# A change to a kernel

A Trainium2 kernel in Tile. Each change is traced through the code before it is run; then its result is given, and at the end why.

## The inputs

From the reference program:

~~~python
D_MODEL = 1024
BATCH = 1
SEQ = 1024
DEPTH = 1
DEC_BATCH = 1
DEC_SEQ = 64
PAST_LEN = 512
CHUNK = 64
Q_BLOCK = 128
NORM_EPS = 1e-6
SSM_D_INNER = 2 * D_MODEL
SSM_HEAD_DIM = 64
SSM_HEADS = SSM_D_INNER // SSM_HEAD_DIM
SSM_GROUPS = 4
SSM_HEADS_PER_GROUP = SSM_HEADS // SSM_GROUPS
SSM_D_STATE = 128
SSM_CONV = 4
SSM_CONV_DIM = SSM_D_INNER + 2 * SSM_GROUPS * SSM_D_STATE
DT_MIN = 1e-3
DT_MAX = 1e-1
ATT_HEADS = 8
ATT_HEAD_DIM = 64
ATT_QK_WIDTH = 2 * ATT_HEADS * ATT_HEAD_DIM
ATT_V_WIDTH = ATT_HEADS * 2 * ATT_HEAD_DIM
ROPE_THETA = 500000.0
ROT_DIM = ATT_HEAD_DIM // 4
D_FF = 2816
FFN_CONV = 3
IN_SIZES = (SSM_D_INNER, SSM_CONV_DIM, SSM_HEADS, ATT_QK_WIDTH, ATT_QK_WIDTH, ATT_V_WIDTH, D_MODEL, D_MODEL)
IN_WIDTH = sum(IN_SIZES)
kernel_name = "hybrid_ssd_diffattn_convffn_stream_step"
~~~

The reference program's inputs, by name, type and shape:

~~~text
x_prompt: float32 [1, 1024, 1024]
x_sample: float32 [1, 64, 1024]
cache_k: float32 [1, 1, 512, 16, 64]
cache_v: float32 [1, 1, 512, 8, 128]
state_ssm: float32 [1, 1, 32, 64, 128]
state_ssm_conv: float32 [1, 1, 3, 3072]
state_ffn_conv: float32 [1, 1, 2, 2816]
norm_mix_w: float32 [1, 1024]
w_in: float32 [1, 1024, 10272]
ssm_conv_w: float32 [1, 4, 3072]
ssm_conv_b: float32 [1, 3072]
ssm_dt_bias: float32 [1, 32]
ssm_a_log: float32 [1, 32]
ssm_d: float32 [1, 32]
ssm_norm_w: float32 [1, 2048]
q_norm_w: float32 [1, 64]
k_norm_w: float32 [1, 64]
lambda_q1: float32 [1, 64]
lambda_k1: float32 [1, 64]
lambda_q2: float32 [1, 64]
lambda_k2: float32 [1, 64]
subln_w: float32 [1, 128]
w_branch_ssm: float32 [1, 2048, 1024]
w_branch_attn: float32 [1, 1024, 1024]
w_out: float32 [1, 1024, 1024]
norm_ffn_w: float32 [1, 1024]
w_up: float32 [1, 1024, 5632]
ffn_conv_w: float32 [1, 3, 2816]
ffn_conv_b: float32 [1, 2816]
w_down: float32 [1, 2816, 1024]
~~~

## The kernel

This version passes the check below. Parts that the changes do not touch are left out, as marked.

~~~python
import math
from itertools import chain
from contextlib import ExitStack
import concourse.bass as bass
import concourse.tile as tile
from concourse import mybir
from concourse._compat import with_exitstack
F32 = mybir.dt.float32
R32 = mybir.dt.float32r
AF = mybir.ActivationFunctionType
ALU = mybir.AluOpType
AX = mybir.AxisListType
PSUM = bass.MemoryType.PSUM
DRAM = bass.MemoryType.DRAM
P = 128
D = 1024
KT = D // P
TP, TS = 1024, 64
T = TP + TS
PAST = 512
WIDE = ((0, 384), (384, 384), (768, 320))
EPS = 1e-6
LAMBDA_INIT = 0.8 - 0.6 * math.exp(0.0)
NEG = -1.0e30
DFF = 2816
FT = DFF // P
HALF = T // 2
NORM = (128, 256, 256, 256, 192)
LN_EXP = "natural_log_exp_and_others"
DOWN = (4, 4, 4, 4, 3, 3)
FPADW = 2 + TP + 2 + TS
FCONVW = FPADW - 2
CONV_TILES = 24
B_Q, B_K, B_V, B_Z, B_X, B_G = 0, 8, 16, 20, 36, 60
WMAX = 4 * (256 + 16)
ATT_ORDER = (7, 0, 6, 1, 5, 2, 8, 4, 3)
BG = 4
LAG = 2
QR = 10
QSQ = 1
BF = 3
GATE_AT = 2
UPB = 5
NXR = 4
NSQ = 3
QUICK = 400
AT = 4
AHEAD_IN = 100
AHEAD = 100
ZR = 3
ATT_STEPS = 1.9
SCAN_STEPS = 2.5
SPLIT = 5
BRANCH_AT = 9
def group(g):
    return 16 + g, 20 + g, *range(4 * g, 4 * g + 4)
ORDER = (("z", range(4)), ("c", group(0)), ("g", range(15, -1, -1)), ("c", group(1)), ("c", group(2)),
         ("z", range(4, 8)), ("c", group(3)), ("z", range(8, 16)))
O_MIX, O_FFN, O_CW, O_CB, O_SN, O_D = 0, 8, 16, 112, 136, 152
O_QN, O_KN, O_FW, O_FB, O_CS = 168, 176, 184, 250, 272
O_FS, O_DTB, O_AL, O_SUB, O_LAM = 344, 388, 420, 452, 580
N_PRM = 836
@with_exitstack
def hybrid_layer(ctx: ExitStack, tc: tile.TileContext, xT, prm, cst, rope, wvd, win, wbs, wba, wout, wup, wdn,
                 ckT, cv, st0, yT, kT, v, ssm, conv, ffn):
    nc = tc.nc
    V, S, G, PE = nc.vector, nc.scalar, nc.gpsimd, nc.tensor
    act = S.activation
    load = nc.sync.dma_start
    dram = ctx.enter_context(tc.tile_pool(name="dram", bufs=1, space=DRAM))
    cp = ctx.enter_context(tc.tile_pool(name="cp", bufs=1))
    def scratch(name, shape, dt=F32):
        return dram.tile(shape, dt, name=name, tag=name)
# ... lines 74 to 81 left out
    par = cp.tile([P, N_PRM], F32, name="par")
    con = cp.tile([P, 4 * P], F32, name="con")
    ident, ones, tri, blk = (con[:, i * P : (i + 1) * P] for i in range(4))
    eps_t = cp.tile([P, 1], F32, name="eps_t")
    V.memset(eps_t, EPS)
    def col(o):
        return par[:, o : o + 1]
    pm = ctx.enter_context(tc.tile_pool(name="pm", bufs=2, space=PSUM))
    more, at_bank = None, 0
    def acc(w):
        nonlocal at_bank
        at_bank = (at_bank + 1) % 5
        pool, tag = (more, "mx") if more is not None and at_bank < 3 else (pm, "mm")
        t = pool.tile([P, 512], F32, name=tag, tag=tag)
        return t[:, :w]
    wp = tc.alloc_tile_pool(name="wp", bufs=1, side="right")
    xn_pool = tc.alloc_tile_pool(name="xn", bufs=1, side="right")
    xn_hi = xn_pool.tile([P, KT, T], R32, name="xn_hi")
    xn_lo = xn_pool.tile([P, KT, T], R32, name="xn_lo")
    extra, turn, ahead, quick = None, 0, AHEAD_IN, QUICK
    def weights(block, k, m, pool=None):
        nonlocal turn
        if pool is None:
            turn = (turn + 1) % 3
        p, b = (pool, 1) if pool is not None else (extra, 1) if extra is not None and turn == 0 else (wp, 2)
        w = p.tile([P, WMAX], F32, name="w_f", tag="w_f", bufs=b)
        hi = p.tile([P, WMAX], R32, name="w_hi", tag="w_hi", bufs=b)
        lo = p.tile([P, WMAX], R32, name="w_lo", tag="w_lo", bufs=b)
        w, hi, lo = (t[:, : k * m].rearrange("p (k m) -> p k m", k=k) for t in (w, hi, lo))
        with tc.high_priority(ahead):
            load(out=w, in_=block.rearrange("p (k m) -> p k m", k=k))
            S.copy(hi, w)
            V.tensor_tensor(out=lo, in0=w, in1=hi, op=ALU.subtract)
        return hi, lo
    def product(ps, terms):
        n = len(terms)
        for i, (a_hi, a_lo, b_hi, b_lo) in enumerate(terms):
            PE.matmul(ps, a_hi, b_hi, start=i == 0, stop=False)
            PE.matmul(ps, a_hi, b_lo, start=False, stop=False)
            PE.matmul(ps, a_lo, b_hi, start=False, stop=i == n - 1)
    def project(block, evac):
        w_hi, w_lo = weights(block, KT, P)
        for c, w in WIDE:
            ps = acc(w)
            product(ps, [(w_hi[:, k], w_lo[:, k], xn_hi[:, k, c : c + w], xn_lo[:, k, c : c + w]) for k in range(KT)])
            with tc.high_priority(quick or ahead):
                evac(ps, c, w)
            yield
    def branch(stage, pair, src, wts, g0, add, out):
        def octet():
            return [br.tile([P, 8, HALF], R32, name=n, tag=n, bufs=2) for n in ("b_hi", "b_lo")]
        def bring(c, k, hi, lo):
            if stage is None:
                for u, t in enumerate((hi, lo)):
                    load(out=t[:, k].bitcast(F32), in_=src[D * u + P * k : D * u + P * (k + 1), c : c + HALF])
                return
            for a in (0, HALF // 2):
                q = slice(a, a + HALF // 2)
                t = stage()
                load(out=t, in_=src[P * k : P * (k + 1), c + a : c + a + HALF // 2])
                S.copy(hi[:, k, q], t)
                V.tensor_tensor(out=lo[:, k, q], in0=t, in1=hi[:, k, q], op=ALU.subtract)
        parts = [octet(), None]
        for k in range(8):
            bring(0, k, *parts[0])
        for x, c in enumerate((0, HALF)):
            hi, lo = parts[x]
            if x == 0:
                parts[1] = octet()
            for m in range(KT):
                r = slice(P * m, P * (m + 1))
                two = pair()
                gt, at = two[:, :HALF], two[:, HALF:T]
                first = load(out=gt, in_=g_sc[g0 + P * m : g0 + P * (m + 1), c : c + HALF])
                if add is not None:
                    load(out=at, in_=add[r, c : c + HALF])
                w_hi, w_lo = weights(wts[m], KT, P)
                if x == 0 and m >= LAG:
                    with tc.issue_after(first.ins):
                        for k in range(8 * (m - LAG) // (8 - LAG), 8 * (m - LAG + 1) // (8 - LAG)):
                            bring(HALF, k, *parts[1])
                for a in (0, HALF // 2):
                    q = slice(a, a + HALF // 2)
                    ps = acc(HALF // 2)
                    product(ps, [(w_hi[:, k], w_lo[:, k], hi[:, k, q], lo[:, k, q]) for k in range(KT)])
                    with tc.high_priority(ahead):
                        V.scalar_tensor_tensor(gt[:, q], gt[:, q], 1.0, ps, ALU.add, ALU.mult)
                if add is not None:
                    V.tensor_tensor(out=gt, in0=gt, in1=at, op=ALU.add)
                out(m, c, gt)
                yield
    def store(dst):
        return lambda m, c, t: load(out=dst[P * m : P * (m + 1), c : c + HALF], in_=t)
    def run(gen):
        for _ in gen:
            pass
    def rstd_of(pool, out, mean, w, tag, scale=1.0, top=384):
        t = [pool.tile([P, top], F32, name=f"{tag}{i}", tag=f"{tag}{i}") for i in range(2)]
        u, r = (x[: out.shape[0], :w] for x in t)
        act(u, mean, AF.Ln, bias=eps_t[: out.shape[0]], scale=scale)
        act(r, u, AF.Exp, scale=-0.5)
        V.tensor_scalar(u, mean, -0.5 * scale, -0.5 * EPS, ALU.mult, ALU.add)
        V.tensor_tensor(out=u, in0=u, in1=r, op=ALU.mult)
        V.tensor_tensor(out=u, in0=u, in1=r, op=ALU.mult)
        V.scalar_tensor_tensor(out, u, 1.5, r, ALU.add, ALU.mult)
    dq = tc.alloc_tile_pool(name="dq", bufs=1)
    dt_tok, dtw, nacum, decs = (dq.tile([P, 9, 32], F32, name=n) for n in ("dt_tok", "dtw", "nacum", "decs"))
    conv_o = dq.tile([P, CONV_TILES, 6], F32, name="conv_o")
    s1 = ExitStack()
    ps1 = s1.enter_context(tc.tile_pool(name="ps1", bufs=1, space=PSUM))
    more = s1.enter_context(tc.tile_pool(name="psx", bufs=3, space=PSUM))
    def stat(w):
        t = ps1.tile([P, 512], F32, name="st", tag="st", bufs=3)
        return t[:, :w]
    st = tc.alloc_tile_pool(name="st", bufs=1, side="right")
    extra = tc.alloc_tile_pool(name="wx1", bufs=1, side="right")
    first = tc.alloc_tile_pool(name="wx0", bufs=1, side="right")
    with tc.tile_pool(name="nx", bufs=1) as nx:
        S.preload_act_table_set(LN_EXP)
        c = 0
        for x, w in enumerate(NORM):
            xc = nx.tile([P, KT, max(NORM)], F32, name="xc", tag="xc", bufs=3)
            ps = stat(w)
            for k in range(KT):
                load(out=xc[:, k, :w], in_=xT[:, k, c : c + w])
                if x == 0 and k == 3:
                    load(out=con, in_=cst)
            if x == 0:
                load(out=par, in_=prm)
            for k in range(KT):
                sq = nx.tile([P, max(NORM)], F32, name="nsq", tag="nsq", bufs=NSQ)
                if k % 2:
                    (G if x else V).tensor_tensor(out=sq[:, :w], in0=xc[:, k, :w], in1=xc[:, k, :w], op=ALU.mult)
                else:
                    act(sq[:, :w], xc[:, k, :w], AF.Square)
                PE.matmul(ps, ones, sq[:, :w], start=k == 0, stop=k == KT - 1)
            rs = nx.tile([P, max(NORM)], F32, name="nrs", tag="nrs", bufs=2)
            rstd_of(nx, rs[:, :w], ps, w, "nn", 1.0 / D, max(NORM))
            for k in range(KT):
                xr = nx.tile([P, max(NORM)], F32, name="nxr", tag="nxr", bufs=NXR)
                (G if k % 3 == 2 else V).tensor_tensor(out=xr[:, :w], in0=xc[:, k, :w], in1=rs[:, :w], op=ALU.mult)
                act(xn_hi[:, k, c : c + w], xr[:, :w], AF.Copy, scale=col(O_MIX + k))
                V.scalar_tensor_tensor(xn_lo[:, k, c : c + w], xr[:, :w], col(O_MIX + k), xn_hi[:, k, c : c + w], ALU.mult, ALU.subtract)
            c += w
    def staged(name):
        return st.tile([P, 384], F32, name=name, tag="zr", bufs=ZR)
    def values(f, dt=None, pools=(None, None)):
        m = 256 if dt is None else 272
        w2 = [weights(win[B_V + 2 * f - 4 + u] if dt is None else wvd[2 * f + u], 4, m, pools[u]) for u in range(2)]
        for i in range(9):
            n = min(P, T - i * P)
            ps = acc(m)[:n]
            product(ps, [(xn_hi[:, k, P * i : P * i + n], xn_lo[:, k, P * i : P * i + n],
                          w2[k // 4][0][:, k % 4], w2[k // 4][1][:, k % 4]) for k in range(KT)])
            vo = staged("vo")[:, :256]
            with tc.high_priority(quick or ahead):
                S.copy(vo[:n], ps[:, :256])
                if dt is not None:
                    V.tensor_tensor(out=dt[:n, i, 16 * f : 16 * f + 16], in0=ps[:, 256:],
                                    in1=par[:n, O_DTB + 16 * f : O_DTB + 16 * f + 16], op=ALU.add)
            load(out=v[P * i : P * i + n, 256 * f : 256 * (f + 1)], in_=vo[:n])
            yield
    V.memset(dtw[TS:, 8], 0.0)
    two = [values(0, dtw), values(1, dtw, (extra, first))]
    for _ in range(9):
        for u in two:
            next(u)
    quick = None
    first.release()
    with tc.tile_pool(name="qk", bufs=1) as qk:
        rp = qk.tile([P, 2, T], F32, name="rp")
        load(out=rp, in_=rope)
        wq8 = qk.tile([P, 8], F32, name="wq8")
        V.tensor_scalar_mul(wq8, par[:, O_QN : O_QN + 8], 0.125)
        def row(name, w=T):
            t = qk.tile([P, T], F32, name=name, tag="qr", bufs=QR)
            return t[:, :w]
        def split_out(src, j, n, to):
            hi = qk.tile([P, T], R32, name="qh", tag="qh", bufs=2)[:, :n]
            lo = qk.tile([P, T], R32, name="ql", tag="ql", bufs=2)[:, :n]
            S.copy(hi, src)
            V.tensor_tensor(out=lo, in0=src, in1=hi, op=ALU.subtract)
            for u, t in enumerate((hi, lo)):
                load(out=to[D * u + P * j : D * u + P * (j + 1), :], in_=t.bitcast(F32))
        def heads(blk0, wcol, to, plain):
            ss = row("ss")
            rows = [row("qr") for _ in range(KT)]
            def block(j):
                r = rows[j]
                def evac(ps, c, w):
                    S.copy(r[:, c : c + w], ps)
                    if j == 0:
                        act(ss[:, c : c + w], ps, AF.Square)
                    else:
                        sq = qk.tile([P, 384], F32, name="qsq", tag="qsq", bufs=QSQ)
                        act(sq[:, :w], ps, AF.Square)
                        V.tensor_tensor(out=ss[:, c : c + w], in0=ss[:, c : c + w], in1=sq[:, :w], op=ALU.add)
                return project(win[blk0 + j], evac)
            tiles = [block(j) for j in range(KT)]
            run(chain(*tiles))
            rs = qk.tile([P, T], F32, name="qrs", tag="qrs")
            for c, w in WIDE:
                ps = stat(w)
                PE.matmul(ps, blk, ss[:, c : c + w], start=True, stop=True)
                rstd_of(qk, rs[:, c : c + w], ps, w, "qn", 1.0 / 64)
            def finish(j):
                if plain is not None:
                    load(out=plain[P * j : P * (j + 1), :], in_=rows[j])
                split_out(rows[j], j, T, to)
            for j in range(2, KT):
                V.scalar_tensor_tensor(rows[j], rows[j], wcol(j), rs, ALU.mult, ALU.mult)
                finish(j)
            for j in range(2):
                V.scalar_tensor_tensor(rows[j], rows[j], wcol(j), rs, ALU.mult, ALU.mult)
            for c in (0, T // 2):
                cs = slice(c, c + T // 2)
                t1 = qk.tile([P, T // 2], F32, name="t1", tag="t1")
                t2 = qk.tile([P, T // 2], F32, name="t2", tag="t2")
                x1, x2, co, si = rows[0][:, cs], rows[1][:, cs], rp[:, 0, cs], rp[:, 1, cs]
                V.tensor_tensor(out=t1, in0=x2, in1=si, op=ALU.mult)
                V.tensor_tensor(out=t2, in0=x1, in1=si, op=ALU.mult)
                V.tensor_tensor(out=x1, in0=x1, in1=co, op=ALU.mult)
                V.tensor_tensor(out=x1, in0=x1, in1=t1, op=ALU.subtract)
                V.tensor_tensor(out=x2, in0=x2, in1=co, op=ALU.mult)
                V.tensor_tensor(out=x2, in0=x2, in1=t2, op=ALU.add)
            for j in range(2):
                finish(j)
        def steps():
            small = lambda n: qk.tile([P, 9, 32], F32, name=n, tag=n)
            da, e, t, t2 = (small(n) for n in ("da", "de", "dt", "dt2"))
            u = dtw
            act(e, u, AF.Abs)
            act(e, e, AF.Exp, scale=-1.0)
            V.tensor_scalar_add(t, e, 2.0)
            V.reciprocal(t, t)
            V.tensor_tensor(out=t, in0=t, in1=e, op=ALU.mult)
            V.tensor_tensor(out=t2, in0=t, in1=t, op=ALU.mult)
            V.tensor_scalar(e, t2, 1.0 / 17, None, ALU.mult)
            for n in (15, 13, 11, 9, 7, 5, 3):
                V.scalar_tensor_tensor(e, e, 1.0 / n, t2, ALU.add, ALU.mult)
            V.scalar_tensor_tensor(e, e, 1.0, t, ALU.add, ALU.mult)
            V.tensor_scalar_max(u, u, 0.0)
            V.scalar_tensor_tensor(dt_tok, e, 2.0, u, ALU.mult, ALU.add)
            an = qk.tile([P, 32], F32, name="an")
            act(an, par[:, O_AL : O_AL + 32], AF.Exp)
            V.scalar_tensor_tensor(da, dt_tok, -1.0, an.unsqueeze(1).to_broadcast([P, 9, 32]), ALU.mult, ALU.mult)
            V.memset(da[TS:, 8, :], 0.0)
            flat = lambda x: x.rearrange("p a b -> p (a b)")
            pa = stat(288)
            PE.matmul(pa, tri, flat(da), start=True, stop=True)
            V.tensor_scalar(flat(nacum), pa, -1.0, None, ALU.mult)
            pl = stat(288)
            PE.matmul(pl, ones, flat(da), start=True, stop=True)
            act(flat(decs), pl, AF.Exp)
            V.tensor_tensor(out=flat(dtw), in0=pl, in1=flat(nacum), op=ALU.add)
            act(dtw, dtw, AF.Exp)
            V.tensor_tensor(out=dtw, in0=dtw, in1=dt_tok, op=ALU.mult)
            af, ef = row("af")[:32], row("ef")[:32]
            for c, w in WIDE:
                pf = stat(512)
                for i in range(c // P, -(-(c + w) // P)):
                    n = min(P, T - i * P)
                    PE.matmul(pf[:32, i * P - c : i * P - c + n], da[:n, i], tri[:n, :n], start=True, stop=True)
                V.tensor_copy(af[:, c : c + w], pf[:32, :w])
                act(ef[:, c : c + w], pf[:32, :w], AF.Exp)
            load(out=a_sc, in_=af)
            load(out=e_sc, in_=ef)
        steps()
        heads(B_Q, lambda j: wq8[:, j : j + 1], q_st, None)
        run(values(2))
        run(values(3))
        for j in range(KT):
            ck = row("ck", PAST)
            load(out=ck, in_=ckT[P * j : P * (j + 1), :])
            split_out(ck, j, PAST, c_st)
        heads(B_K, lambda j: col(O_KN + j), k_st, kT)
    s1.close()
    more = None
    ahead = AHEAD
    extra.release()
    extra = None
    cv_pool = tc.alloc_tile_pool(name="cv", bufs=1, side="right")
    def gate_tiles(tiles):
        for j in tiles:
            def evac(ps, c, w):
                gt = staged("gt")[:, :w]
                act(gt, ps, AF.Tanh, scale=0.5)
                load(out=g_sc[P * j : P * (j + 1), c : c + w], in_=gt)
            yield from project(win[B_G + j], evac)
    def z_tiles(tiles):
        for j in tiles:
            def evac(ps, c, w):
                zr = staged("zr")[:, :w]
                S.copy(zr, ps)
                load(out=z_sc[P * j : P * (j + 1), c : c + w], in_=zr)
            yield from project(win[B_Z + j], evac)
    def conv_tiles(tiles):
        for f in tiles:
            tail = None
            def evac(ps, c, w):
                nonlocal tail
                n = min(w, TP - c)
                pre = cv_pool.tile([P, 387], F32, name="pre", tag="pre", bufs=2)
                cc = cv_pool.tile([P, 384], F32, name="cc", tag="cc", bufs=3)
                if tail is None:
                    G.memset(pre[:, 0:3], 0.0)
                else:
                    G.tensor_copy(pre[:, 0:3], tail)
                S.copy(pre[:, 3 : 3 + n], ps[:, :n])
                tail, m = pre[:, n : n + 3], w
                if n < w:
                    m = w + 3
                    G.tensor_copy(pre[:, n + 3 : n + 6], par[:, O_CS + 3 * f : O_CS + 3 * f + 3])
                    S.copy(pre[:, n + 6 : w + 6], ps[:, n:])
                    G.tensor_copy(conv_o[:, f, 0:3], tail)
                    G.tensor_copy(conv_o[:, f, 3:6], pre[:, w + 3 : w + 6])
                cw = lambda i: col(O_CW + 4 * f + i)
                act(cc[:, :m], pre[:, :m], AF.Identity, bias=col(O_CB + f), scale=cw(0))
                for i in range(1, 4):
                    V.scalar_tensor_tensor(cc[:, :m], pre[:, i : i + m], cw(i), cc[:, :m], ALU.mult, ALU.add)
                load(out=x_sc[P * f : P * (f + 1), c : c + n], in_=cc[:, :n])
                if n < w:
                    load(out=x_sc[P * f : P * (f + 1), c + n : c + w], in_=cc[:, n + 3 : m])
            yield from project(win[B_X + f], evac)
    def stream():
        for kind, which in ORDER:
            yield from {"c": conv_tiles, "z": z_tiles, "g": gate_tiles}[kind](which)
    filler, spare = stream(), 0.0
    def fill(rate):
        nonlocal spare
        spare += rate
        while spare >= 1:
            next(filler, None)
            spare -= 1
    with tc.tile_pool(name="at", bufs=1) as at, tc.tile_pool(name="psa", bufs=1, space=PSUM) as pa:
        lam = at.tile([P, 4], F32, name="lam")
        lt = at.tile([P, 512], F32, name="lt", tag="a_t", bufs=AT)[:, :64]
        wsub = at.tile([P, P], F32, name="wsub")
        V.tensor_scalar_mul(wsub, par[:, O_SUB : O_SUB + P], 1.0 - LAMBDA_INIT)
        for i in range(2):
            a = O_LAM + 128 * i
            V.tensor_tensor(out=lt, in0=par[:, a : a + 64], in1=par[:, a + 64 : a + 128], op=ALU.mult)
            V.reduce_sum(lam[:, i : i + 1], lt, axis=AX.X)
            act(lam[:, i : i + 1], lam[:, i : i + 1], AF.Exp)
        nlam = at.tile([P, 1], F32, name="nlam")
        V.tensor_tensor(out=nlam, in0=lam[:, 1:2], in1=lam[:, 0:1], op=ALU.subtract)
        V.tensor_scalar_add(nlam, nlam, -LAMBDA_INIT)
        def head_tiles(h):
            def fetch(name, n, b, parts):
                t = at.tile([P, n], R32, name=name, tag=name, bufs=b)
                for lo, src in parts:
                    load(out=t[lo : lo + src.shape[0]].bitcast(F32), in_=src)
                return t
            by_head = lambda d: [d.rearrange("(x h) t -> h x t", h=16)[2 * h + c] for c in range(2)]
            q, k, ck = by_head(q_st), by_head(k_st), by_head(c_st)
# ... lines 437 to 441 left out
            v_t = at.tile([P, 9, P], F32, name="v_t", tag="v_t", bufs=2)
            load(out=v_t[:, :8], in_=v[0:TP, P * h : P * (h + 1)].rearrange("(a p) e -> p a e", p=P))
            load(out=v_t[:TS, 8], in_=v[TP:T, P * h : P * (h + 1)])
            cv_t = at.tile([P, 4, P], F32, name="cv_t", tag="cv_t", bufs=1)
            load(out=cv_t, in_=cv[:, P * h : P * (h + 1)].rearrange("(a p) e -> p a e", p=P))
            return q_t, kh_t, kl_t, ch_t, cl_t, v_t, cv_t
        def attend(h, i, tiles, o_t, ssq, s0):
            q_t, kh_t, kl_t, ch_t, cl_t, v_t, cv_t = tiles
            n = min(P, T - i * P)
            nk = P * (i + 1) if i < 8 else PAST + TS
            sm = at.tile([P, 2], F32, name="sm", tag="sm", bufs=3)
            mx = at.tile([P, 2], F32, name="mx", tag="mx", bufs=3)
            both = None
            sc = []
            for c in range(2):
                if nk <= 512:
                    if both is None:
                        both = pa.tile([P, 1024], F32, name="sc", tag="sc", bufs=2)
                    ps = both[:, 512 * c : 512 * c + 512]
                else:
                    ps = pa.tile([P, 1024], F32, name="sc", tag="sc", bufs=2)
                sc.append(ps)
                for a in range(0, nk, 512):
                    b = min(512, nk - a)
                    if i < 8:
                        r_hi, r_lo = kh_t[c][:, a : a + b], kl_t[c][:, a : a + b]
                    elif a == 0:
                        r_hi, r_lo = ch_t[c], cl_t[c]
                    else:
                        r_hi, r_lo = kh_t[c][:, TP:T], kl_t[c][:, TP:T]
                    lhs = q_t[c][:, P * i : P * i + n]
                    PE.matmul(ps[:n, a : a + b], lhs, r_hi, start=True, stop=False)
                    PE.matmul(ps[:n, a : a + b], lhs, r_lo, start=False, stop=True)
                if both is None:
                    if i < 8:
                        V.memset(ps[0:64, nk - 64 : nk], NEG)
                    V.tensor_reduce(out=mx[:n, c : c + 1], in_=ps[:n, :nk], axis=AX.X, op=ALU.max, negate=True)
            if both is not None:
                b3 = both.rearrange("p (c k) -> p c k", c=2)
                V.memset(b3[0:64, :, nk - 64 : nk], NEG)
                V.tensor_reduce(out=mx[:n], in_=b3[:n, :, :nk], axis=AX.X, op=ALU.max, negate=True)
            pr = []
            for c in range(2):
                p_t = at.tile([P, 1024], F32, name="p_t", tag="p_t", bufs=4)
                dst = s0[:n, i : i + 1] if c == 0 else sm[:n, 0:1]
                act(p_t[:n, :nk], sc[c][:n, :nk], AF.Exp, bias=mx[:n, c : c + 1], accum_out=dst)
                pr.append(p_t)
            V.reciprocal(sm[:n, 1:2], sm[:n, 0:1])
            V.scalar_tensor_tensor(sm[:n, 1:2], sm[:n, 1:2], nlam[:n], s0[:n, i : i + 1], ALU.mult, ALU.mult)
            V.scalar_tensor_tensor(pr[1][:n, :nk], pr[1][:n, :nk], sm[:n, 1:2], pr[0][:n, :nk], ALU.mult, ALU.add)
            yield
            a_t = []
            nb = -(-nk // P)
            for b0 in range(0, nb, 4):
                pt = pa.tile([P, 512], F32, name="pt", tag="pt", bufs=2)
                a4 = at.tile([P, 512], F32, name="a_t", tag="a_t", bufs=AT)
                a_t.append(a4)
                full = 0
                for b in range(b0, min(nb, b0 + 4)):
                    kw = min(P, nk - b * P)
                    PE.transpose(pt[:kw, (b - b0) * P : (b - b0) * P + n], pr[1][:n, b * P : b * P + kw], ident[:n, :n])
                    full += kw == P
                m3 = lambda x, k: x.rearrange("p (a b) -> p a b", b=P)[:, :k, :n]
                if full:
                    if (i + b0 // 4) % 2:
                        S.copy(m3(a4, full), m3(pt, full))
                    else:
                        V.tensor_copy(m3(a4, full), m3(pt, full))
                else:
                    V.tensor_copy(a4[:TS, :n], pt[:TS, :n])
            po = pa.tile([P, 512], F32, name="po", tag="pt", bufs=2)
            for b in range(nb):
                kw = min(P, nk - b * P)
                if i < 8:
                    rhs = v_t[:, b]
                elif b < 4:
                    rhs = cv_t[:, b]
                else:
                    rhs = v_t[:TS, 8]
                PE.matmul(po[:n, :P], a_t[b // 4][:kw, b % 4 * P : b % 4 * P + n], rhs, start=b == 0, stop=b == nb - 1)
            S.copy(o_t[:n, i], po[:n, :P])
            act(po[:n, P : 2 * P], po[:n, :P], AF.Square, accum_out=ssq[:n, i : i + 1])
            yield
        def head_out(h, o_t, ssq, s0):
            ms, rs, t0, t1 = (at.tile([P, 9], F32, name=n, tag=n, bufs=2) for n in ("ms", "ors", "on0", "on1"))
            V.tensor_tensor(out=ms, in0=s0, in1=s0, op=ALU.mult)
            V.tensor_scalar(ms, ms, EPS * 128, None, ALU.mult)
            V.tensor_tensor(out=ms, in0=ms, in1=ssq, op=ALU.add)
            act(t0, ms, AF.Ln, scale=1.0 / 128)
            act(t0, t0, AF.Exp, scale=-0.5)
            V.tensor_scalar(ms, ms, -0.5 / 128, None, ALU.mult)
            V.tensor_tensor(out=ms, in0=ms, in1=t0, op=ALU.mult)
            V.tensor_tensor(out=t1, in0=ms, in1=t0, op=ALU.mult)
            V.scalar_tensor_tensor(rs, t1, 1.5, t0, ALU.add, ALU.mult)
            for b0 in range(0, 9, 4):
                pt = pa.tile([P, 512], F32, name="pt2", tag="pt", bufs=2)
                top = min(9, b0 + 4)
                for i in range(b0, top):
                    n = min(P, T - i * P)
                    V.scalar_tensor_tensor(o_t[:n, i], o_t[:n, i], rs[:n, i : i + 1], wsub[:n], ALU.mult, ALU.mult)
                    PE.transpose(pt[:, (i - b0) * P : (i - b0) * P + n], o_t[:n, i], ident[:n, :n])
                w = min(T, top * P) - b0 * P
                hi, lo = (at.tile([P, 512], R32, name=n, tag="a_t", bufs=AT)[:, :w] for n in ("oh", "ol"))
                S.copy(hi, pt[:, :w])
                V.tensor_tensor(out=lo, in0=pt[:, :w], in1=hi, op=ALU.subtract)
                for u, t in enumerate((hi, lo)):
                    load(out=o_sc[D * u + P * h : D * u + P * (h + 1), b0 * P : b0 * P + w], in_=t.bitcast(F32))
        late = []
        for h in range(8):
            tiles = head_tiles(h)
            o_t = at.tile([P, 9, P], F32, name="o_t", tag="o_t", bufs=2)
            ssq = at.tile([P, 9], F32, name="ssq", tag="ssq", bufs=2)
            s0 = at.tile([P, 9], F32, name="s0", tag="s0", bufs=2)
            V.memset(ssq, 1.0)
            V.memset(s0, 1.0)
            last = None
            for x, i in enumerate(ATT_ORDER):
                unit = attend(h, i, tiles, o_t, ssq, s0)
                next(unit)
                if last is not None:
                    run(last)
                last = unit
                for f in late:
                    f()
                late = []
                fill(ATT_STEPS)
            run(last)
            late = [lambda h=h, o=o_t, q=ssq, s=s0: head_out(h, o, q, s)]
        late[0]()
    with tc.tile_pool(name="sp", bufs=1) as sp, tc.tile_pool(name="pss", bufs=1, space=PSUM) as pss:
        def fetch(g, c, w):
            t = sp.tile([P, 10, 384], F32, name="in", tag="in", bufs=2)
            four = slice(4 * P * g, 4 * P * (g + 1))
            for u in range(2):
                load(out=t[:, u, :w], in_=x_sc[P * (16 + 4 * u + g) : P * (17 + 4 * u + g), c : c + w])
            for u, d in ((2, x_sc), (6, z_sc)):
                load(out=t[:, u : u + 4, :w], in_=d[four, c : c + w].rearrange("(j p) t -> p j t", p=P))
            return t
        def gate(t, w, after=None):
            with tc.issue_after(after.ins) if after is not None else ExitStack():
                for u in range(0, 10, SPLIT):
                    last = act(t[:, u : u + SPLIT, :w], t[:, u : u + SPLIT, :w], AF.Silu)
            with tc.issue_after(last.ins):
                S.preload_act_table_set(LN_EXP)
            return t[:, 0:2], t[:, 2:6], t[:, 6:10, :w]
        def step(g, ch, o, bx, xs, y, state):
            L = P if ch < 8 else TS
            c0, cs = P * ch, slice(o, o + L)
            h8 = slice(8 * g, 8 * g + 8)
            bc = sp.tile([P, 8, P], F32, name="bc", tag="bc", bufs=3)
            load(out=bc[:, :, :L], in_=a_sc[h8, c0 : c0 + L].unsqueeze(0).to_broadcast([P, 8, L]))
            e2 = sp.tile([P, 4, P], F32, name="e2", tag="e2", bufs=2)
# ... lines 594 to 597 left out
            tr = pss.tile([P, 512], F32, name="tr", tag="tr")
            for j in range(4):
                PE.transpose(tr[:L, P * j : P * (j + 1)], xs[:, j, cs], ident)
            cb = pss.tile([P, 512], F32, name="cb", tag="cb")
            PE.transpose(cb[:L, 0:P], bx[:, 0, cs], ident)
            PE.matmul(cb[:L, P : P + L], bx[:, 0, cs], bx[:, 1, cs], start=True, stop=True)
            b_cb = sp.tile([P, 2 * P], F32, name="b_cb", tag="b_cb", bufs=2)
            S.copy(b_cb[:L, : P + L], cb[:L, : P + L])
            xdt = sp.tile([P, 8, 64], F32, name="xdt", tag="xdt", bufs=2)
            xw = sp.tile([P, 8, 64], F32, name="xw", tag="xw", bufs=2)
# ... lines 608 to 614 left out
            yi = pss.tile([P, 4, P], F32, name="yi", tag="yi")
# ... lines 616 to 618 left out
            if ch == 8:
                state = sp.tile([P, 512], F32, name="state", tag="state", bufs=2)
                load(out=state, in_=st0[:, 512 * g : 512 * (g + 1)])
            if state is not None:
                ye = pss.tile([P, 4, P], F32, name="ye", tag="ye")
# ... lines 624 to 629 left out
            up = pss.tile([P, 512], F32, name="stp", tag="stp")
            PE.matmul(up, b_cb[:L, :P], xw[:L].rearrange("p e q -> p (e q)"), start=True, stop=True)
            new = sp.tile([P, 512], F32, name="state", tag="state", bufs=2)
# ... lines 633 to 641 left out
        def gated(g, c, w, xs, zt, y):
# ... lines 643 to 650 left out
            ps = pss.tile([P, 512], F32, name="gst", tag="gst")[:, :w]
            PE.matmul(ps, ones, zt[:, 0], start=True, stop=True)
            rs = sp.tile([P, 384], F32, name="grs", tag="grs", bufs=2)[:, :w]
# ... lines 654 to 657 left out
        def scan():
# ... lines 659 to 661 left out
            for i, (g, c, w) in enumerate(spans):
# ... lines 663 to 667 left out
                y = sp.tile([P, 4, 384], F32, name="y", tag="y", bufs=2)
# ... lines 669 to 675 left out
        def stage():
            return bs.tile([P, HALF // 2], F32, name="b_f", tag="b_f", bufs=BF)
        def pair():
            return bs.tile([P, T], F32, name="b_g", tag="b_g", bufs=BG)
        def branch_tiles():
            nonlocal br, bs
            cv_pool.release()
            st.release()
            xn_pool.release()
            br = tc.alloc_tile_pool(name="br", bufs=1, side="right")
            bs = tc.alloc_tile_pool(name="bs", bufs=1, side="right")
            yield from branch(None, pair, o_sc, wba, D, None, store(m_sc))
            yield from branch(stage, pair, y_sc[:D], wbs[0], 0, m_sc, store(n_sc))
# ... lines 689 to 693 left out
        load(out=conv, in_=conv_o)
        run(filler)
    dq.release()
    mix_pool = tc.alloc_tile_pool(name="mixp", bufs=1)
    mix = [mix_pool.tile([P, KT, T], R32, name=f"mix{i}") for i in range(2)]
    def mixed(m, c, t):
        q = slice(c, c + HALF)
        S.copy(mix[0][:, m, q], t)
        V.tensor_tensor(out=mix[1][:, m, q], in0=t, in1=mix[0][:, m, q], op=ALU.subtract)
# ... lines 703 to 705 left out
    x2_pool = tc.alloc_tile_pool(name="x2", bufs=1, side="right")
    x2_hi = x2_pool.tile([P, KT, T], R32, name="x2_hi")
    x2_lo = x2_pool.tile([P, KT, T], R32, name="x2_lo")
    psf = ctx.enter_context(tc.tile_pool(name="psf", bufs=1, space=PSUM))
    with tc.tile_pool(name="op", bufs=1) as op:
        for c, w in WIDE:
            cs = slice(c, c + w)
            x1 = []
            s1_t = op.tile([P, 384], F32, name="s1", tag="s1")[:, :w]
            for m in range(KT):
                x = op.tile([P, 384], F32, name="x1", tag="x1", bufs=11)[:, :w]
# ... lines 717 to 725 left out
                else:
                    sq = op.tile([P, 384], F32, name="sq", tag="sq", bufs=2)[:, :w]
                    act(sq, x, AF.Square)
                    G.tensor_tensor(out=s1_t, in0=s1_t, in1=sq, op=ALU.add)
            ps = psf.tile([P, 512], F32, name="st2", tag="st2")[:, :w]
            PE.matmul(ps, ones, s1_t, start=True, stop=True)
            rs = op.tile([P, 384], F32, name="rs", tag="rs")[:, :w]
            rstd_of(op, rs, ps, w, "n2", 1.0 / D)
            for k in range(KT):
                xr = op.tile([P, 384], F32, name="xr", tag="xr", bufs=2)[:, :w]
# ... lines 736 to 739 left out
    extra = tc.alloc_tile_pool(name="wx2", bufs=1)
    with tc.tile_pool(name="fq", bufs=1) as fq, tc.tile_pool(name="fp", bufs=1) as fp:
        ffn_o = fq.tile([P, FT, 4], F32, name="ffn_o")
        xa = fp.tile([P, KT, T], F32, name="xa")
        for m in range(KT):
            load(out=xa[:, m], in_=x1_sc[P * m : P * (m + 1), :])
        def up(block):
            w_hi, w_lo = weights(block, KT, P)
            for c, w in WIDE:
                ps = psf.tile([P, 512], F32, name="up", tag="up", bufs=UPB)[:, :w]
                product(ps, [(w_hi[:, k], w_lo[:, k], x2_hi[:, k, c : c + w], x2_lo[:, k, c : c + w]) for k in range(KT)])
                yield ps, c, w
        def hidden(f):
            pre = fq.tile([P, FPADW], F32, name="fpre", tag="fpre")
# ... lines 754 to 762 left out
            cc = fq.tile([P, FCONVW], F32, name="fcc", tag="fcc", bufs=2)
# ... lines 764 to 768 left out
            hi = fp.tile([P, T], R32, name="f_hi", tag="f_hi", bufs=5)
            lo = fp.tile([P, T], R32, name="f_lo", tag="f_lo", bufs=5)
# ... lines 771 to 797 left out
        load(out=ffn, in_=ffn_o)
# ... lines 799 to 801 left out
def pack(inputs):
    import numpy as np
    A = {k: np.asarray(a) for k, a in inputs.items()}
    def blocks(w, m=P):
        k, n = w.shape
        return np.ascontiguousarray(w.reshape(k // P, P, n // m, m).transpose(2, 1, 0, 3).reshape(n // m, P, -1))
    def rows(v):
        return v.reshape(-1, P).T
# ... lines 810 to 827 left out
    prm = np.concatenate([
        rows(A["norm_mix_w"][0]), rows(A["norm_ffn_w"][0]),
        A["ssm_conv_w"][0].reshape(4, 24, P).transpose(2, 1, 0).reshape(P, 96), rows(A["ssm_conv_b"][0]),
        rows(A["ssm_norm_w"][0]), rows(np.repeat(A["ssm_d"][0], 64)),
        hd(A["q_norm_w"][0]), hd(A["k_norm_w"][0]),
        A["ffn_conv_w"][0].reshape(3, FT, P).transpose(2, 1, 0).reshape(P, 3 * FT), rows(A["ffn_conv_b"][0]),
# ... lines 834 to 839 left out
    cst = np.concatenate([np.eye(P), np.ones((P, P)), i[:, None] <= i[None, :], (i[:, None] % 16) == (i[None, :] % 16)], 1)
# ... lines 841 to 855 left out
_OUTS = [((D, T), "float32"), ((D, T), "float32"), ((T, D), "float32"), ((2, P, 2 * D), "float32"),
         ((P, CONV_TILES, 6), "float32"), ((P, FT, 4), "float32")]
def unpack(got):
    import numpy as np
    yT, kT, v, ssm, conv, ffn = got
# ... lines 861 to 870 left out
def kernel(**inputs):
# ... lines 872 to 877 left out
    arrays, args = {}, []
    for name, a in pack(inputs).items():
        arrays[f"in_{name}_dram"] = a
        args.append(nc.dram_tensor(f"in_{name}_dram", a.shape, _mybir.dt.from_np(a.dtype), kind="ExternalInput").ap())
    for i, (shape, dtype) in enumerate(_OUTS):
        dt = _mybir.dt.from_np(_np.dtype(dtype))
        args.append(nc.dram_tensor(f"out_{i}_dram", shape, dt, kind="ExternalOutput").ap())
# ... lines 885 to 889 left out
~~~

## The check

Each version is built for the chip and then run in the instruction-level simulator with its race detector on. The run must end, and the outputs must be finite and agree with the reference within bounds. A version can fail by a data race, a semaphore race, a deadlock, NaN or inf, wrong values, a read of memory that it has not written, or a refusal by the build. The simulator fills memory that was never written with NaN and refuses most reads of bytes that still belong to an earlier tile. Tile gives a tile its slot at its first write; tiles of one tag take their slots in the order in which the code first writes them, while other ready work may be reordered; a deadlock over slots is found when the kernel is built.

## Change 1, to the kernel above

~~~diff
--- before.py
+++ after.py
@@ -1,5 +1,5 @@
 import math
-from itertools import chain
+from itertools import accumulate, chain
 from contextlib import ExitStack
 import concourse.bass as bass
 import concourse.tile as tile
@@ -196,56 +196,82 @@
     st = tc.alloc_tile_pool(name="st", bufs=1, side="right")
     extra = tc.alloc_tile_pool(name="wx1", bufs=1, side="right")
     first = tc.alloc_tile_pool(name="wx0", bufs=1, side="right")
-    with tc.tile_pool(name="nx", bufs=1) as nx:
-        S.preload_act_table_set(LN_EXP)
-        c = 0
-        for x, w in enumerate(NORM):
-            xc = nx.tile([P, KT, max(NORM)], F32, name="xc", tag="xc", bufs=3)
-            ps = stat(w)
-            for k in range(KT):
-                load(out=xc[:, k, :w], in_=xT[:, k, c : c + w])
-                if x == 0 and k == 3:
-                    load(out=con, in_=cst)
-            if x == 0:
-                load(out=par, in_=prm)
-            for k in range(KT):
-                sq = nx.tile([P, max(NORM)], F32, name="nsq", tag="nsq", bufs=NSQ)
-                if k % 2:
-                    (G if x else V).tensor_tensor(out=sq[:, :w], in0=xc[:, k, :w], in1=xc[:, k, :w], op=ALU.mult)
-                else:
-                    act(sq[:, :w], xc[:, k, :w], AF.Square)
-                PE.matmul(ps, ones, sq[:, :w], start=k == 0, stop=k == KT - 1)
-            rs = nx.tile([P, max(NORM)], F32, name="nrs", tag="nrs", bufs=2)
-            rstd_of(nx, rs[:, :w], ps, w, "nn", 1.0 / D, max(NORM))
-            for k in range(KT):
-                xr = nx.tile([P, max(NORM)], F32, name="nxr", tag="nxr", bufs=NXR)
-                (G if k % 3 == 2 else V).tensor_tensor(out=xr[:, :w], in0=xc[:, k, :w], in1=rs[:, :w], op=ALU.mult)
-                act(xn_hi[:, k, c : c + w], xr[:, :w], AF.Copy, scale=col(O_MIX + k))
-                V.scalar_tensor_tensor(xn_lo[:, k, c : c + w], xr[:, :w], col(O_MIX + k), xn_hi[:, k, c : c + w], ALU.mult, ALU.subtract)
-            c += w
     def staged(name):
         return st.tile([P, 384], F32, name=name, tag="zr", bufs=ZR)
-    def values(f, dt=None, pools=(None, None)):
+    def values(f, dt=None, pools=(None, None), rtok=None):
         m = 256 if dt is None else 272
         w2 = [weights(win[B_V + 2 * f - 4 + u] if dt is None else wvd[2 * f + u], 4, m, pools[u]) for u in range(2)]
-        for i in range(9):
+        def product_of(i):
             n = min(P, T - i * P)
             ps = acc(m)[:n]
             product(ps, [(xn_hi[:, k, P * i : P * i + n], xn_lo[:, k, P * i : P * i + n],
                           w2[k // 4][0][:, k % 4], w2[k // 4][1][:, k % 4]) for k in range(KT)])
+            return ps, i, n
+        def read(ps, i, n):
             vo = staged("vo")[:, :256]
             with tc.high_priority(quick or ahead):
-                S.copy(vo[:n], ps[:, :256])
-                if dt is not None:
-                    V.tensor_tensor(out=dt[:n, i, 16 * f : 16 * f + 16], in0=ps[:, 256:],
-                                    in1=par[:n, O_DTB + 16 * f : O_DTB + 16 * f + 16], op=ALU.add)
+                if dt is None:
+                    S.copy(vo[:n], ps[:, :256])
+                else:
+                    act(vo[:n], ps[:, :256], AF.Copy, scale=rtok[:n, i : i + 1])
+                    V.scalar_tensor_tensor(dt[:n, i, 16 * f : 16 * f + 16], ps[:, 256:], rtok[:n, i : i + 1],
+                                           par[:n, O_DTB + 16 * f : O_DTB + 16 * f + 16], ALU.mult, ALU.add)
             load(out=v[P * i : P * i + n, 256 * f : 256 * (f + 1)], in_=vo[:n])
-            yield
-    V.memset(dtw[TS:, 8], 0.0)
-    two = [values(0, dtw), values(1, dtw, (extra, first))]
-    for _ in range(9):
-        for u in two:
-            next(u)
+        return product_of, read
+    with tc.tile_pool(name="nx", bufs=1) as nx:
+        S.preload_act_table_set(LN_EXP)
+        xs = nx.tile([P, KT, T], F32, name="xs")
+        rs_all = nx.tile([P, T], F32, name="rs_all")
+        rtok = dq.tile([P, 9], F32, name="rtok")
+        spans = list(zip(accumulate(NORM, initial=0), NORM))
+        def bring_x(c, w):
+            for k in (0, 4):
+                load(out=xs[:, k : k + 4, c : c + w], in_=xT[:, k : k + 4, c : c + w])
+        def scaled(c, w):
+            cs = slice(c, c + w)
+            for k in range(KT):
+                act(xn_hi[:, k, cs], xs[:, k, cs], AF.Copy, scale=col(O_MIX + k))
+                V.scalar_tensor_tensor(xn_lo[:, k, cs], xs[:, k, cs], col(O_MIX + k), xn_hi[:, k, cs], ALU.mult, ALU.subtract)
+            ps = stat(w)
+            for k in range(KT):
+                sq = nx.tile([P, max(NORM)], F32, name="nsq", tag="nsq", bufs=NSQ)[:, :w]
+                act(sq, xs[:, k, cs], AF.Square)
+                PE.matmul(ps, ones, sq, start=k == 0, stop=k == KT - 1)
+            rstd_of(nx, rs_all[:, cs], ps, w, "nn", 1.0 / D, max(NORM))
+        def by_token(c, w):
+            for o in range(0, w, P):
+                n, a = min(P, w - o), (c + o) // P
+                ps = stat(1)
+                PE.matmul(ps[:n], rs_all[:, c + o : c + o + n], ident[:, 0:1], start=True, stop=True)
+                V.tensor_copy(rtok[:n, a : a + 1], ps[:n])
+        def normed(c, w):
+            cs = slice(c, c + w)
+            for k in range(KT):
+                x = xs[:, k, cs]
+                V.tensor_tensor(out=x, in0=x, in1=rs_all[:, cs], op=ALU.mult)
+                act(xn_hi[:, k, cs], x, AF.Copy, scale=col(O_MIX + k))
+                V.scalar_tensor_tensor(xn_lo[:, k, cs], x, col(O_MIX + k), xn_hi[:, k, cs], ALU.mult, ALU.subtract)
+        V.memset(dtw[TS:, 8], 0.0)
+        bring_x(*spans[0])
+        load(out=par[:, :16], in_=prm[:, :16])
+        two = [values(0, dtw, rtok=rtok)]
+        load(out=con, in_=cst)
+        bring_x(*spans[1])
+        two.append(values(1, dtw, (extra, first), rtok))
+        load(out=par[:, 16:], in_=prm[:, 16:])
+        for c, w in spans[2:]:
+            bring_x(c, w)
+        scaled(*spans[0])
+        for x, (c, w) in enumerate(spans):
+            if x + 1 < len(spans):
+                scaled(*spans[x + 1])
+            got = [(read, mul(i)) for i in range(c // P, -(-(c + w) // P)) for mul, read in two]
+            by_token(c, w)
+            for read, args in got:
+                read(*args)
+            if x:
+                normed(*spans[x - 1])
+        normed(*spans[-1])
     quick = None
     first.release()
     with tc.tile_pool(name="qk", bufs=1) as qk:
@@ -348,8 +374,10 @@
             load(out=e_sc, in_=ef)
         steps()
         heads(B_Q, lambda j: wq8[:, j : j + 1], q_st, None)
-        run(values(2))
-        run(values(3))
+        for f in (2, 3):
+            mul, read = values(f)
+            for i in range(9):
+                read(*mul(i))
         for j in range(KT):
             ck = row("ck", PAST)
             load(out=ck, in_=ckT[P * j : P * (j + 1), :])
~~~

### Trace

1. Hunks in order.
 - The import gains `accumulate`.
 - The old `nx` block goes: tags `xc`, `nsq`, `nrs`, `nxr` and the split of squares and scaling over `G`.
 - `values` stops being a generator. It returns `product_of` and `read`, and takes `rtok`.
 - A new `nx` block holds `xs` [128,8,1088], `rs_all` [128,1088], `nsq` and `nn0/nn1`. `rtok` [128,9] goes into `dq`. It adds `bring_x`, `scaled`, `by_token`, `normed`, split loads of `par`, and a loop over five spans using PSUM tags `st`, `mx`, `mm`.
 - `run(values(2))` and `run(values(3))` become explicit loops.

2. Spans. `accumulate(NORM, initial=0)` gives 0, 128, 384, 640, 896, 1088, and `zip` stops at five: (0,128), (128,256), (384,256), (640,256), (896,192). The token blocks from `range(c // P, -(-(c + w) // P))` are 0; 1,2; 3,4; 5,6; 7,8. Each of the nine appears once, and each lies wholly inside its span: block 8 has n = 64, columns 1024 to 1088.

3. Algebra. `scaled` writes `xn_hi`/`xn_lo` from x times the norm weight, without the per-token factor. That factor is constant along the contraction, so the product must be multiplied by it per output row. `read` does so: `act(vo[:n], ps[:, :256], AF.Copy, scale=rtok[:n, i : i + 1])` for v, and `ps * rtok + bias` for dt. The bias is added after scaling, as `ALU.mult, ALU.add` states. The formula matches the old one.

4. Does `rtok` hold the right number? `PE.matmul(ps[:n], rs_all[:, c + o : c + o + n], ident[:, 0:1], ...)` computes lhsT.T @ rhs, so row p is the sum over k of rs_all[k, c+o+p]·ident[k,0], which is rs_all[0, c+o+p]. The `ones` matmul puts the same sum in every partition, so row 0 is as good as any. Column a = (c+o)//128: span 1 gives 1, 2; the last gives 7 with n=128 and 8 with n=64. `rtok[64:, 8]` stays unwritten, but `read` uses `[:n]` with n=64, so no NaN is picked up.

5. Operands. The new matmul is all F32: stationary [128,n], moving [128,1], output [n,1] in one bank, with `start=True` over its own tile. `V.tensor_copy` moves F32 from PSUM. The `scalar_tensor_tensor` has one PSUM tensor (`ps[:, 256:]`, 16 columns of 272), a [P,1] SBUF scalar and an SBUF second tensor. The Trainium skill's PSUM page allows at most one PSUM tensor input on VectorE and does not count pointer scalars, so this form is legal. No GpSimd work remains here that could touch PSUM.

6. First writes before reads.
 - `par[:, :16]` covers O_MIX 0 to 7, the only columns `scaled` and `normed` use. O_DTB = 388 lies in `par[:, 16:]`, whose load is written before any `read`.
 - `con` is loaded before the first `ones` and `ident` use.
 - `bring_x` runs for all five spans before `scaled(*spans[0])`, with k groups 0–3 and 4–7 filling all eight tiles.
 - `eps_t` is set far above. `dtw[TS:, 8]` is cleared by memset, and the other `dtw` entries are written by the two halves (16·f).

7. Can the accumulator banks deadlock, now that products are issued before their scale exists? `acc` steps `at_bank` from 0: 1 mx, 2 mx, 3 mm, 4 mm, 0 mx, then repeats. Span 0 holds two tiles (mx, mx). Span 1 holds four: mm, mm, mx, mx. Span 2 takes mx, mm, mm, mx; span 3 takes mx, mx, mm, mm; span 4 takes mx, mx, mx, mm. The most at once is three `mx` and two `mm`, exactly within `bufs=3` and `bufs=2`. What do the held tiles wait for? `by_token` of the same span, which needs an `st` bank and `rs_all`. `scaled` of that span was written a trip earlier.

8. `st` banks: three. The order is scaled 0, scaled 1, token 0, scaled 2, tokens 1 and 2, and so on, ending with tokens 7 and 8. A `scaled` bank is freed by `rstd_of` (one `act`, one `V.tensor_scalar` on `mean`), and a token bank by `V.tensor_copy`. Neither release depends on an accumulator tile. So the chain runs accumulator → rtok → st → rstd, and back to nothing. There is no cycle. PSUM total: pm 2 + ps1 3 + psx 3 = 8 banks, unchanged.

9. Overwriting `xn`. `normed(*spans[x - 1])` rewrites columns that the span's products read. Those products were traced in trip x-1, and the access history puts the new writes after them. `normed` multiplies `xs` in place after `scaled` has read it, again by traced order. Span 4 is handled after the loop, so every column is normalized before `heads` and `values(2)` read it. Is any unnormalized column left? Trips 1 to 4 cover spans 0 to 3, and the last call covers 4.

10. Names and closures. `product_of` returns `(ps, i, n)` and `read(*args)` takes that order. The comprehension pairs each `read` with its own `mul(i)`, so f=0 and f=1 keep their own `w2` and `dt` columns. `weights` is now called at once instead of at first `next`. values(0) takes turns 1 and 2, both `wp` with two buffers; values(1) uses `extra` and `first` without turning. k·m = 4·272 = 1088 = WMAX. `first.release()` still follows all uses. `values(2)` and `values(3)` have dt None and take the plain `S.copy` branch; `rtok` is None and unused there.

11. Space in `nx`: 34816 + 4352 + 3·1024 + 2·1024 = 44288, against 35840 before. Beside it: cp about 5424, dq 5184 + 64, wp 26112, xn 69632, st 4608, wx1 and wx0 26112. The sum is about 181.4 KB, far under the limit of about 208 KiB.

12. `rtok` also stays in `dq` through the `qk` phase, where space is tight. qk: rp 8704, wq8 32, qr 43520, qh/ql 17408, qsq 1536, qrs 4352, qn 3072, t1/t2 4352, small 4608, an 128: 87712. The rest: 5424 + 5184 + 26112 + 69632 + 4608 + 13056 = 124016. Total 211728, plus 64 for `rtok` padded is 211792, leaving about 1,200 bytes below the limit of about 208 KiB. It fits. Attention and scan tiles are partly left out, so those totals cannot be formed; their growth is the same 64 bytes.

13. Making `rtok` in `dq` after `nx` is opened: is a late tile in a lower pool accepted? `st` in the passing code gets its first tile, `vo`, after `wx1` and `wx0` were stacked on it, so pool size is not fixed when the next pool opens.

14. Precision: hi and lo come from unnormalized x times weight, and the relative split error is unchanged. The ACT functions used (Copy, Square, Ln, Exp) are those of the old block.

15. Weighing. No fault was found. The riskiest new access is the read of held accumulator tiles through `rtok[:n, i : i + 1]`, closed by `V.tensor_copy(rtok[:n, a : a + 1], ps[:n])` with matching a and n, and by the bank count of step 7. What remains is the 64 bytes in the unseen totals and the one-column matmul. The forecast is a pass.

Verdict before the run: it passes the check (chance of passing: 85 in 100).

### Result

The version passed the check.

## Why change 1 passed

A near version read memory that it had not written, or went out of bounds:

~~~text
RuntimeError: Attempt to read data for sbuf tensor rtok_117 (id: 18) accessed memory that's uninitialized
~~~

From that version to this one:

~~~diff
--- before.py
+++ after.py
@@ -202,11 +202,11 @@
         m = 256 if dt is None else 272
         w2 = [weights(win[B_V + 2 * f - 4 + u] if dt is None else wvd[2 * f + u], 4, m, pools[u]) for u in range(2)]
-        if dt is not None:
-            yield
-        for i in range(9):
+        def product_of(i):
             n = min(P, T - i * P)
             ps = acc(m)[:n]
             product(ps, [(xn_hi[:, k, P * i : P * i + n], xn_lo[:, k, P * i : P * i + n],
                           w2[k // 4][0][:, k % 4], w2[k // 4][1][:, k % 4]) for k in range(KT)])
+            return ps, i, n
+        def read(ps, i, n):
             vo = staged("vo")[:, :256]
             with tc.high_priority(quick or ahead):
@@ -218,5 +218,5 @@
                                            par[:n, O_DTB + 16 * f : O_DTB + 16 * f + 16], ALU.mult, ALU.add)
             load(out=v[P * i : P * i + n, 256 * f : 256 * (f + 1)], in_=vo[:n])
-            yield
+        return product_of, read
     with tc.tile_pool(name="nx", bufs=1) as nx:
         S.preload_act_table_set(LN_EXP)
@@ -255,9 +255,8 @@
         bring_x(*spans[0])
         load(out=par[:, :16], in_=prm[:, :16])
-        two = [values(0, dtw, rtok=rtok), values(1, dtw, (extra, first), rtok)]
-        next(two[0])
+        two = [values(0, dtw, rtok=rtok)]
         load(out=con, in_=cst)
         bring_x(*spans[1])
-        next(two[1])
+        two.append(values(1, dtw, (extra, first), rtok))
         load(out=par[:, 16:], in_=prm[:, 16:])
         for c, w in spans[2:]:
@@ -267,8 +266,8 @@
             if x + 1 < len(spans):
                 scaled(*spans[x + 1])
-            for _ in range(-(-w // P)):
-                for u in two:
-                    next(u)
+            got = [(read, mul(i)) for i in range(c // P, -(-(c + w) // P)) for mul, read in two]
             by_token(c, w)
+            for read, args in got:
+                read(*args)
             if x:
                 normed(*spans[x - 1])
@@ -376,6 +375,8 @@
         steps()
         heads(B_Q, lambda j: wq8[:, j : j + 1], q_st, None)
-        run(values(2))
-        run(values(3))
+        for f in (2, 3):
+            mul, read = values(f)
+            for i in range(9):
+                read(*mul(i))
         for j in range(KT):
             ck = row("ck", PAST)
~~~

The easiest break was the read of `rtok`. Each `read` with `dt` given uses `scale=rtok[:n, i : i + 1]` on ScalarE and the same column on VectorE, and the only writer is `V.tensor_copy(rtok[:n, a : a + 1], ps[:n])` inside `by_token`. The deciding rule comes from the code and the message: a read traced before the write has no write to wait for.

This version traces all products of a span with `got = [(read, mul(i)) ...]`, then `by_token(c, w)`, then `read(*args)`. Column and rows agree: span (896, 192) writes column 7 with n = 128 and column 8 with n = 64, and block 8 is read on 64 rows.

In the near version one `next(u)` traced both the product and its scaled read, and `by_token(c, w)` came after that loop. Block 0 therefore read `rtok` before anything had written it, as the message says of `rtok_117`. The message does not name the instruction; likely it is one of block 0's two kinds of scaled read.

Holding products back costs accumulator banks. The most held at once is four tiles, never more than three `mx` or two `mm`, which are the `bufs` of those pools.

On a chip. No chip run of this version is shown, and a pass in the simulator leaves that open.

The trace in hindsight. Step 15 decided it, naming the read of `rtok` and its writer. Step 4 had matched columns and rows, and step 7 had counted the held tiles; recounted, spans hold 2, 4, 4, 4 and 4 tiles, at most three `mx` and two `mm`. The order `by_token(c, w)` before `read(*args)` was never quoted, and step 6 left `rtok` out of its first-write list, so the near version's fault was only partly closed. No step's conclusion is false, but step 12's sum is 16 bytes short: it pads `rtok` and `eps_t` to 32 bytes but not `par`, whose 3344 bytes take 3360. The total is then 211808 bytes, about 1,200 under the limit of about 208 KiB, and it still fits. Its attention and scan totals rested on left-out lines. The pass settles for the simulator the unseen space totals and the one-column matmul, the two doubts step 15 left open.

To carry over. When a scale moves from before a matmul to the evacuation of its result, check that the scale's write is traced before every evacuation that reads it, and that the accumulators held meanwhile fit their `bufs`.
